# A change to a kernel

A Trainium2 kernel in Tile. Each change is traced through the code before it is run; then its result is given, and at the end why.

## The inputs

From the reference program:

~~~python
D_MODEL = 2048
BATCH = 1
SEQ = 256
DEPTH = 2
GRID_W = 64
CTX_LEN = 256
N_MIXERS = 2
N_RET_LAYERS = (DEPTH + 1) // 2
N_ATTN_LAYERS = DEPTH // 2
RET_HEADS = 8
RET_DK = D_MODEL // RET_HEADS
RET_DV = 2 * RET_DK
RET_CHUNK = 128
RET_QK_W = RET_HEADS * RET_DK
RET_V_W = RET_HEADS * RET_DV
RET_IN = 2 * RET_QK_W + 2 * RET_V_W
ATTN_HEADS = 16
ATTN_KV_HEADS = 4
ATTN_HEAD_DIM = D_MODEL // ATTN_HEADS
ATTN_GROUP = ATTN_HEADS // ATTN_KV_HEADS
WINDOW = 128
ATTN_BLOCK = 128
ATTN_Q_W = ATTN_HEADS * ATTN_HEAD_DIM
ATTN_KV_W = ATTN_KV_HEADS * ATTN_HEAD_DIM
ATTN_IN = 2 * ATTN_Q_W + 2 * ATTN_KV_W
ROPE_BASE = 10000.0
EPS = 1e-6
NEG_INF = -1e30
DEPTH_2 = 1
MEM_LEN = 256
HEAD_DIM = 128
MOBA_HEADS = 8
MOBA_BLOCK = 256
MOBA_TOPK = 3
MOBA_Q_CHUNK = 16
DIL_CONFIGS = ((128, 1), (512, 4), (2048, 16))
DIL_HEADS_PER_GROUP = 4
MEM_HEADS = 4
MEM_HEAD_DIM = 256
ROPE_THETA = 10000.0
RMS_EPS = 1e-6
NEG = -1e30
N_BRANCH = 3
W_A = MOBA_HEADS * HEAD_DIM
def setup_inputs(seed=0):
    out = dict(first_inputs(seed))
    for name, value in second_inputs(seed + 1).items():
        if name != "x":
            out[name + "_2"] = value
    return out
def setup_inputs(seed=0):
    import zlib
    import numpy as np
    out = dict(_drawn_inputs(seed))
    spreads = {}
    factors = {'ada_b': 5.337,
     'ret_norm_gain': 2.804,
     'attn_q_gain': 8.0,
     'attn_k_gain': 8.0,
     'attn_sink': 8.0,
     'norm_in_g_2': 6.421,
     'norm_mem_g_2': 8.0}
    for name, (base, spread) in spreads.items():
        noise = np.random.default_rng([zlib.crc32(name.encode()), seed]).standard_normal(out[name].shape)
        drawn = base * np.exp(spread * noise) if base else spread * noise
        out[name] = __import__('jax').numpy.asarray(drawn.astype(out[name].dtype))
    for name, factor in factors.items():
        out[name] = (out[name] * factor).astype(out[name].dtype)
    return out
~~~

## The kernel

This version passes the check below. Parts that the changes do not touch are left out, as marked.

~~~python
from collections import deque
from contextlib import ExitStack
import numpy as np
import concourse.bass as bass
import concourse.tile as tile
from concourse import mybir
from concourse._compat import with_exitstack
F16 = mybir.dt.float16
F32 = mybir.dt.float32
F32R = mybir.dt.float32r
AF = mybir.ActivationFunctionType
ALU = mybir.AluOpType
AX = mybir.AxisListType
P = 128
D = 2048
NT = 256
# ... lines 17 to 19 left out
C_ID = 0
C_RROPE = 128
C_AROPE = C_RROPE + 1024
C_SROPE = C_AROPE + 512
C_MWIN = C_SROPE + 512
# ... lines 25 to 30 left out
def _constants():
# ... lines 32 to 57 left out
    def mask(ok):
        return np.where(ok, f(0), f(NEG)).astype(f).reshape(P, -1)
    cst[:, C_MWIN : C_MWIN + 512] = mask(np.abs(d) <= 128)
    cst[:, C_MCAUS : C_MCAUS + 512] = mask(d >= 0)
    for g, (w, r) in enumerate(((128, 1), (512, 4), (2048, 16))):
        o = C_MDIL + g * 512
        cst[:, o : o + 512] = mask((d >= 0) & (d <= w) & (d % r == 0))
# ... lines 65 to 67 left out
    iot = np.stack([np.maximum(r, 0), np.maximum(-r, 0), 128 + u - p, 384 - u + p], 1)
    return cst, iot.reshape(P, -1).astype(np.float16)
class Unit:
    def __init__(self, pieces):
        self.pieces = pieces
        self.raw = None
class Step:
# ... lines 75 to 80 stand in the diff
    nc = tc.nc
    V, S, PE, G, SY = nc.vector, nc.scalar, nc.tensor, nc.gpsimd, nc.sync
    cp = ctx.enter_context(tc.tile_pool(name="cp", bufs=1))
    rg = ctx.enter_context(tc.tile_pool(name="rg", bufs=1))
    tp = ctx.enter_context(tc.tile_pool(name="tp", bufs=1))
    wp = ctx.enter_context(tc.tile_pool(name="wp", bufs=3))
    ps_g = ctx.enter_context(tc.tile_pool(name="ps_g", bufs=8, space=bass.MemoryType.PSUM))
    dp = ctx.enter_context(tc.tile_pool(name="dp", bufs=1, space=bass.MemoryType.DRAM))
    ctx.enter_context(tc.manual_schedule())
    cnt = [0]
    def nm(s):
        cnt[0] += 1
        return f"{s}_{cnt[0]}"
    def reg(i, shape, dt=F32):
        return rg.tile([P] + list(shape), dt, tag=f"c{i}", name=nm(f"c{i}"))
    def et(shape=(512,), dt=F32):
        return tp.tile([P] + list(shape), dt, tag="e", name=nm("e"), bufs=4)
    def bt(shape=(512,), dt=F32):
        return tp.tile([P] + list(shape), dt, tag="b", name=nm("b"), bufs=5)
    def rrt(shape, dt=F32):
        return tp.tile([P] + list(shape), dt, tag="rr", name=nm("rr"))
    def iot_(shape, dt=F32):
        return tp.tile([P] + list(shape), dt, tag="io", name=nm("io"))
    def st(shape):
        return tp.tile([P] + list(shape), F32, tag="s", name=nm("s"), bufs=12)
    def pg(shape=(512,)):
        return ps_g.tile([P] + list(shape), F32, tag="g", name=nm("g"))
    def pa(shape=(512,)):
        return ps_g.tile([P] + list(shape), F32, tag="g", name=nm("a"))
    def const(shape, name, dt=F32):
        return cp.tile([P] + list(shape), dt, tag=name, name=name)
    def f32(ap):
        return ap.bitcast(F32)
    def split(src, H, L):
        S.copy(H, src)
        V.tensor_sub(L, src, f32(H))
    def mm3(ps, a, b, start, stop):
        PE.matmul(ps, a[0], b[0], start=start, stop=False)
        PE.matmul(ps, a[0], b[1], start=False, stop=False)
        PE.matmul(ps, a[1], b[0], start=False, stop=stop)
    bgq = deque()
    steps = []
    def pump(n):
        while n and bgq:
            try:
                next(bgq[0])
                n -= 1
            except StopIteration:
                bgq.popleft()
    def drain():
        while bgq:
            pump(1)
    flags = set()
    def drain_until(flag):
        while flag not in flags:
            pump(1)
    def ada_unit(W, r0, c0, fn):
        steps.append(Step(Unit([(0, 512, W[r0 : r0 + 512, c0 : c0 + 512])]), None, fn))
    def gemm(W, units, cols, mode, prov, done, nt=2, interleave=None, narrow=False):
        box = {}
        mine = []
        nm_ = 4 if mode == "B" else nt
        nk = 4 * len(units)
        pack = 2 if mode == "B" and narrow else 1
        def make(hs, u, half):
            def fn(wH, wL):
                if hs == 0:
                    box["ps"] = []
                for m in range(nm_):
                    if hs == 0:
                        if pack == 1:
                            box["ps"].append(pg())
                        elif m % 2 == 0:
                            bank = pg([2, NT])
                            box["ps"] += [bank[:, 0], bank[:, 1]]
                    ps = box["ps"][m]
                    head, tail = m % pack == 0, m % pack == pack - 1
                    for q in range(2):
                        kt = 4 * u + 2 * half + q
                        first = hs == 0 and q == 0
                        last = hs * 2 + q == nk - 1
                        if mode == "B":
                            w = (wH[:, q, m * P : m * P + P], wL[:, q, m * P : m * P + P])
                            pieces = prov(kt)
                            for H, L, o, n in pieces:
                                mm3(ps[:, o : o + n], w, (H, L), first and head and o == 0, last and tail and o == pieces[-1][2])
                        else:
                            mm3(ps, prov(kt, m), (wH[:, q], wL[:, q]), first, last)
                if hs * 2 + 2 == nk:
                    done(box["ps"])
            return fn
        hs = 0
        for u in units:
            un = Unit([(o, n, W[u * 512 : u * 512 + 512, c0 : c0 + n]) for o, (c0, n) in _offs(cols)])
            for half in range(2):
                s = Step(un, half, make(hs, u, half))
                steps.append(s)
                mine.append(s)
                hs += 1
            if interleave:
                interleave()
        return mine
    def _offs(cols):
        o, r = 0, []
        for c0, n in cols:
            r.append((o, (c0, n)))
# ... lines 187 to 202 stand in the diff
        rows(v2, 48 * l, A["ada_b"][l], 48)
    rows(v2, 96, A["attn_q_gain"][0], 1)
# ... lines 205 to 219 stand in the diff
    V.memset(one32, 1.0)
    ones = const([P], "ones", F32R)
    V.tensor_copy(ones, one32)
    one64 = et([64])
    V.memset(one64, 0.0)
    V.memset(one64[:, 32:33], 1.0)
    sel = const([64], "sel", F32R)
    V.tensor_copy(sel, one64)
    cT = const([KT, 32], "cT")
    V.memset(cT, 0.0)
    vec1 = const([96], "vec1")
    vec2 = const([98], "vec2")
    ngain = vec1[:, 0:32]
    memg = vec1[:, 32:48]
    ing = vec1[:, 48:64]
    retg = vec1[:, 64:96]
    adab = vec2[:, 0:96]
    qgain = vec2[:, 96:97]
    kgain = vec2[:, 97:98]
    tv = pa([P])
    PE.transpose(tv, v1, ident)
# ... lines 241 to 264 stand in the diff
        W = A["ada_w"][l]
        def unit(u):
            def fn(raw):
                if u == 0:
                    box["ps"] = pa()
                for j in range(4):
                    PE.matmul(
# ... lines 272 to 278 left out
                if u == 3:
                    bgq.appendleft(fin())
            return fn
        def fin():
            e = et()
            S.copy(e, box["ps"])
            yield
            yield
            t = pa([4, 4, 32])
            for f in range(4):
                PE.transpose(t[:, f], e[:, f * P : f * P + P], ident)
            m = st([4, 2])
            V.tensor_reduce(m, t[:, :, :, 0:2].rearrange("p f j i -> p f i j"), axis=AX.X, op=ALU.add)
            which, f0 = c // 4, (c % 4) * 4
            b0 = l * 48 + c * 4
            dst = mods[l][which][:, f0 : f0 + 4, :]
            bias = adab[:, b0 : b0 + 4].unsqueeze(2).to_broadcast([P, 4, 2])
            if which == 1:
                gb = ngain[:, l * 16 + f0 : l * 16 + f0 + 4].unsqueeze(2).to_broadcast([P, 4, 2])
                V.tensor_tensor(m, m, bias, op=ALU.add)
                V.scalar_tensor_tensor(dst, m, 1.0, gb, op0=ALU.add, op1=ALU.mult)
            else:
                V.tensor_tensor(dst, m, bias, op=ALU.add)
            if after:
                after()
        return [lambda u=u: ada_unit(W, u * 512, c * 512, unit(u)) for u in range(4)]
    mkD = dp.tile([8, P, NT], F32, name="mkD")
    mvD = dp.tile([2, P, 1024], F32, name="mvD")
    xD = dp.tile([4, P, 4, 512], F32, name="xD")
    yD = dp.tile([8, P, 4, 512], F32, name="yD")
# ... lines 309 to 359 stand in the diff
            for t in range(4):
                PE.transpose(ps[:, t * P : t * P + P], xn[t][:, f * P : f * P + P], ident)
            if f % 2:
                S.copy(xT[f // 4][:, f % 4], ps)
            else:
                V.tensor_copy(xT[f // 4][:, f % 4], ps)
            if f % 4 == 3:
                G.dma_start(xD[f // 4], xT[f // 4])
            yield
    xH, xL = [None] * 4, [None] * 4
    def gen_h(j):
        xH[j] = reg(j, [4, 512], F32R)
        xL[j] = reg(4 + j, [4, 512], F32R)
        sh, sc, _ = mods[0]
        for k in range(4):
            kt = 4 * j + k
            t = et()
            V.tensor_tensor(t, xT[j][:, k], rb0, op=ALU.mult)
            for i in range(2):
# ... lines 379 to 390 stand in the diff
            prov=lambda kt: [(mH[kt // 8][:, kt % 8], mL[kt // 8][:, kt % 8], 0, NT)], done=done, narrow=True,
        )
    def mem_v(c):
# ... lines 394 to 400 stand in the diff
            prov=lambda kt, m: (
                mH[kt // 8][:, kt % 8, m * P : m * P + P],
                mL[kt // 8][:, kt % 8, m * P : m * P + P],
            ),
            done=done,
        )
    rW = A["ret_w_in"][0]
    iot = iot_([4, 384], F16)
    G.dma_start(iot.rearrange("p a b -> p (a b)"), A["iota"])
    def load_rrope():
        R["rope"] = rrt([2, 2, NT])
        G.dma_start(R["rope"].rearrange("p a b c -> p (a b c)"), A["consts"][:, C_RROPE : C_RROPE + 1024])
    def xprov(kt):
        return [(xH[kt // 4][:, kt % 4], xL[kt // 4][:, kt % 4], 0, 512)]
    def xprovA(kt, m):
# ... lines 416 to 429 left out
                V.tensor_tensor(raw, ps[m][:, 0:NT], R["rope"][:, 0, m % 2], op=ALU.mult)
                V.tensor_tensor(sw, sw, R["rope"][:, 1, m % 2], op=ALU.mult)
# ... lines 432 to 452 left out
    def ret_S(h):
# ... lines 454 to 462 left out
        V.tensor_tensor(G1, G1, G2, op=ALU.add)
# ... lines 464 to 466 left out
        for t in range(2):
# ... lines 468 to 478 left out
            raw = bt()
            V.scalar_tensor_tensor(raw[:, 0:NT], ps[:, 0:NT], 0.0625, G1[:, u0 : u0 + NT], op0=ALU.mult, op1=ALU.mult)
            V.scalar_tensor_tensor(raw[:, NT:512], ps[:, NT:512], 0.0625, E[:, u0 : u0 + NT], op0=ALU.mult, op1=ALU.mult)
            split(raw, PH[:, t * 512 : t * 512 + 512], PL[:, t * 512 : t * 512 + 512])
            yield
        ps = pa([2, NT])
# ... lines 485 to 490 left out
                    d == 0,
                    d == 1,
                )
        raw = bt()
        for t in range(2):
            u0 = P - P * t
# ... lines 497 to 510 stand in the diff
    def ret_PV(h):
        vH, vL, PH, PL = R["vH"], R["vL"], R["PH"], R["PL"]
        o = R["o"] = reg(13, [4, 512])
        acc = None
        for j in range(4):
            ps = pa()
# ... lines 517 to 533 left out
            S.copy(o[:, j], ps)
            sq = bt()
            S.activation(sq, ps, AF.Square)
            if acc is None:
                acc = sq
            else:
                V.tensor_tensor(acc, acc, sq, op=ALU.add)
            yield
        R["r"] = yield from sum_bc(acc, 512, 512)
        yield
    def ret_Y(h):
# ... lines 545 to 547 left out
            V.tensor_tensor(o[:, j], o[:, j], sg[:, j], op=ALU.mult)
            if j % 2:
                yield
        G.dma_start(yD[h], o)
        yield
    def at(step, fn):
# ... lines 554 to 588 stand in the diff
            t = part[name] = reg(region, [4, 512])
            for m in range(4):
                S.copy(t[:, m], ps[m])
        return done
    def part_in(name, done):
        def f(ps):
            for m in range(4):
                V.tensor_tensor(ps[m], ps[m], part[name][:, m], op=ALU.add)
            done(ps)
        return f
    def qk_cols(h):
        return [(h * 256, 256), (2048 + h * 256, 256)]
    def v_cols(h):
# ... lines 602 to 619 stand in the diff
    for h in range(8):
        if h:
            gemm(rW, range(4), qk_cols(h), "B", xprov, ret_qk_done(h), interleave=sp)
            gemm(rW, range(4), v_cols(h), "A", xprovA, ret_v_done(h), nt=4, interleave=sp)
        gemm(rW, range(4), g_cols(h), "B", xprov, ret_g_done(h), interleave=sp)
    oW = A["ret_w_out"][0]
    yH, yL = [None] * 4, [None] * 4
    X1 = {}
    ystage = deque()
# ... lines 629 to 631 left out
    def y_load(kt):
        e = (rrt if (kt // 2) % 2 == 0 else iot_)([2, 512])
        G.dma_start(e, yD[kt // 4][:, kt % 4 : kt % 4 + 2])
        ystage.append(e)
    def y_split(kt):
# ... lines 637 to 640 left out
        split(ystage.popleft(), yH[h][:, j : j + 2], yL[h][:, j : j + 2])
    def y_prefetch(base, kt0):
        gem = [s for s in steps if s.half is not None]
        for i in range(8):
            kt = kt0 + 2 * i
            b = gem[gem.index(base) + i - 2]
            at(b, lambda kt=kt: y_split(kt))
            b = gem[gem.index(base) + i - 4]
            b.post.append(lambda kt=kt: y_load(kt))
    def x1_alloc():
        drain()
        X1["l"] = [reg(8, [8, NT]), reg(9, [8, NT])]
        X1["c"] = [reg(10, [8, NT]), reg(11, [8, NT])]
        for q in range(4):
            f0 = (q % 2) * 4
            G.dma_start(X1["l"][q // 2][:, f0 : f0 + 4], xD[q][:, :, 0:NT])
            G.dma_start(X1["c"][q // 2][:, f0 : f0 + 4], xD[q][:, :, NT:512])
# ... lines 658 to 679 stand in the diff
            if c == 0:
                y_prefetch(mine[0], 16 * half)
                if half == 0:
                    at(mine[6], x1_alloc)
    while adaq:
        adaq.popleft()()
# ... lines 686 to 713 stand in the diff
        ]
    def h1pl(kt):
        return h1p(kt)[:1]
    def h1pA(kt, m):
        k = "lc"[m // 2]
        s = slice((m % 2) * P, (m % 2) * P + P)
        return (h1["H"][k][kt // 8][:, kt % 8, s], h1["L"][k][kt // 8][:, kt % 8, s])
    T = {}
    def rope_sw(dst, src, w):
        for a in range(0, P, 2 * w):
# ... lines 724 to 746 stand in the diff
            V.tensor_tensor(e[:, 0], e[:, 0], T["rope"][:, 1], op=ALU.mult)
            V.tensor_tensor(k, k, T["rope"][:, 0], op=ALU.mult)
            V.tensor_tensor(k, k, e[:, 0], op=ALU.add)
            split(kr[:, m], kH[:, m], kL[:, m])
            yield
    def at_v_done(ps):
        T["vH"] = reg(14, [4, 512], F32R)
# ... lines 754 to 770 stand in the diff
            s = slice(2 * i, 2 * i + 2)
            split(qr[:, 1, s], sq[:, 0, s], sq[:, 1, s])
        yield
        yield
        ps = pa([NT])
        for h in range(4):
            for i in range(2):
                PE.matmul(ps[0:32], sel[:, 32 - h : 64 - h], sq[:, i, h], start=h + i == 0, stop=h + i == 4)
        e = et([NT])
        S.copy(e[0:32], ps[0:32])
        sw = [et([2, NT]), et([2, NT])]
        for i in range(2):
            s = slice(2 * i, 2 * i + 2)
            rope_sw(sw[i], qr[:, 0, s], 32)
        yield
        ps = pa([2, 32])
        for t in range(2):
            PE.transpose(ps[:, t], e[0:32, t * P : t * P + P], ident[0:32, 0:32])
        rq = st([2, 4])
        S.activation(rq, ps[:, :, 0:4], AF.Sqrt, scale=1.0 / P, bias=epsb)
        V.reciprocal(rq, rq)
        V.tensor_scalar(rq, rq, SCALE, None, op0=ALU.mult)
        yield
        qHL = reg(11, [2, 4, NT], F32R)
        for h in range(4):
            w = sw[h // 2][:, h % 2]
            q = qr[:, 0, h]
            G.tensor_tensor(w, w, T["rope"][:, 1], op=ALU.mult)
            G.tensor_tensor(q, q, T["rope"][:, 0], op=ALU.mult)
            G.tensor_tensor(q, q, w, op=ALU.add)
            if h % 2:
# ... lines 802 to 808 stand in the diff
            lambda h: [(T["kH"][:, g], T["kL"][:, g])],
            lambda h, t: (T["vH"][:, t, g * P : g * P + P], T["vL"][:, t, g * P : g * P + P]),
            512, 1,
            lambda h, i: rq[:, i, h : h + 1],
            T["mask"],
            lambda h: g * 4 + h,
            lambda h, j: T["go"][:, 1, h],
            9,
        )
    def attend(nh, qf, kf, vf, nk, nd, scale, mask, sink, of, ptreg):
# ... lines 819 to 825 left out
        def scores(h):
            mx = st([2])
            qs, ks = qf(h), kf(h)
            if nk == NT:
                sb, pb = bt([2, NT]), pa([2, NT])
# ... lines 831 to 833 left out
            for i in range(2):
# ... lines 835 to 837 left out
                if nk > NT:
                    sc = scale(h, i)
# ... lines 840 to 854 left out
        def softmax(h):
# ... lines 856 to 859 left out
            if sink is not None:
                es = st([2])
# ... lines 862 to 896 left out
    def at_g_done(g):
        def done(ps):
            for m in range(4):
                S.activation(T["go"][:, 0, m], ps[m][:, 0:NT], AF.Silu)
            bgq.append(at_y(g))
        return done
    def at_y(g):
        if g == 0:
            Y1["H"] = [reg(4, [8, NT], F32R), reg(5, [8, NT], F32R)]
            Y1["L"] = [reg(6, [8, NT], F32R), reg(7, [8, NT], F32R)]
        o = T["go"][:, 1]
        for i in range(2):
            s = slice(2 * i, 2 * i + 2)
            V.tensor_tensor(o[:, s], o[:, s], T["go"][:, 0, s], op=ALU.mult)
# ... lines 911 to 926 stand in the diff
    gt1 = mods[1][2]
    def out1_done(c):
        def done(ps):
            if c == 0:
                drain()
                X2["T"] = [reg(12, [8, NT]), reg(13, [8, NT])]
                for i in range(2):
                    G.dma_start(X2["T"][i], x1D[i])
                X2["H"] = [reg(0, [8, NT], F32R), reg(1, [8, NT], F32R)]
                X2["L"] = [reg(2, [8, NT], F32R), reg(3, [8, NT], F32R)]
            for m in range(4):
                f = c * 4 + m
                x = X2["T"][f // 8][:, f % 8]
                V.scalar_tensor_tensor(x, ps[m][:, 0:NT], gt1[:, f, 0:1], x, op0=ALU.mult, op1=ALU.add)
                H, L = X2["H"][f // 8][:, f % 8], X2["L"][f // 8][:, f % 8]
                S.activation(H, x, AF.Copy, scale=ing[:, f : f + 1])
                V.scalar_tensor_tensor(L, x, ing[:, f : f + 1], f32(H), op0=ALU.mult, op1=ALU.subtract)
            for m in range(4):
                f = c * 4 + m
                x = X2["T"][f // 8][:, f % 8]
                sq = et([NT]) if f else bt([NT])
                S.activation(sq, x, AF.Square)
# ... lines 949 to 951 left out
                    V.tensor_tensor(X2["acc"], X2["acc"], sq, op=ALU.add)
# ... lines 953 to 955 left out
    def x2_norm():
# ... lines 957 to 959 left out
        rm = rrt([2, 2, NT])
# ... lines 961 to 963 left out
            V.tensor_tensor(X2["rope"][:, i], X2["rope"][:, i], rb, op=ALU.mult)
# ... lines 965 to 977 left out
        r = st([2])
        V.tensor_reduce(r, q, axis=AX.X, op=ALU.add)
        S.activation(r, r, AF.Sqrt, scale=1.0 / D, bias=epsb)
        X2["rc"] = const([2], "rc2")
        V.reciprocal(X2["rc"], r)
        yield
    pW = A["attn_w_out"][0]
    for c in range(4):
        mine = gemm(pW, range(4), [(c * 512, 512)], "B", y1p, out1_done(c), narrow=True)
        if c == 0:
            at(mine[6], drain)
    bW = A["w_in_2"][0]
    def h2p(kt):
        return [(X2["H"][kt // 8][:, kt % 8], X2["L"][kt // 8][:, kt % 8], 0, NT)]
    def h2pA(kt, m):
        s = slice(m * P, m * P + P)
        return (X2["H"][kt // 8][:, kt % 8, s], X2["L"][kt // 8][:, kt % 8, s])
    B = {}
    def rope_done(name, region):
        def done(ps):
            if name == "q":
                drain()
            t = B[name] = reg(region, [2, 4, NT], F32R)
# ... lines 1001 to 1013 stand in the diff
            t = B[name] = reg(region, [2, 2, 512], F32R)
            for m in range(2):
                H, L = t[:, 0, m], t[:, 1, m]
                rc = X2["rc"][:, m : m + 1]
                S.activation(H, ps[m], AF.Copy, scale=rc)
                V.scalar_tensor_tensor(L, ps[m], rc, f32(H), op0=ALU.mult, op1=ALU.subtract)
# ... lines 1020 to 1022 left out
    def gate_done(func, name, then=None):
        def done(ps):
            if func == AF.Sigmoid:
                drain()
            t = B[name] = iot_([4, NT])
            for m in range(4):
                V.tensor_tensor(t[:, m], ps[m][:, 0:NT], X2["rb"], op=ALU.mult)
# ... lines 1030 to 1034 left out
    def load_mask(o):
        m = B["mask"] = X2["mask"]
# ... lines 1037 to 1053 left out
            V.scalar_tensor_tensor(s[:, h], ps, SCALE, B["mask"], op0=ALU.mult, op1=ALU.add)
# ... lines 1055 to 1117 left out
    def qm_done(c):
        def done(ps):
            drain()
# ... lines 1121 to 1193 left out
    M = {}
# ... lines 1195 to 1200 left out
    def proj_done(c, i):
        def done(ps):
# ... lines 1203 to 1205 left out
            acc = M["acc"]
# ... lines 1207 to 1219 left out
    for c in range(4):
        for i, (o, W, n, pr) in enumerate(
            ((15360, A["w_proj_m_2"][0], 2, ymp), (13312, A["w_proj_b_2"][0], 1, ybp), (11264, A["w_proj_a_2"][0], 2, yap))
        ):
            gemm(bW, range(4), [(o + c * 512, 512)], "B", h2p, gate_done(AF.Sigmoid, "gate"), narrow=True)
            gemm(W, range(n), [(c * 512, 512)], "B", pr, proj_done(c, i), narrow=True)
            if c == 0 and i == 0:
                steps[-2 * n].pre.append(lambda: drain())
# ... lines 1228 to 1231 left out
    def fin_done(c):
        def done(ps):
# ... lines 1234 to 1243 left out
            if c == 3:
                r, r2 = st([2]), st([2])
# ... lines 1246 to 1259 left out
    units = []
# ... lines 1261 to 1274 left out
    def split_to(n, last):
        while state[0] < min(n, len(products)):
# ... lines 1277 to 1280 left out
            H = wp.tile([P, 2, 512], F32R, tag="wH", name=nm("wH"))
            L = wp.tile([P, 2, 512], F32R, tag="wL", name=nm("wL"))
            split(s.unit.raw[:, 2 * s.half : 2 * s.half + 2], H, L)
            s.w = (H, L)
            state[0] += 1
    for i, s in enumerate(steps):
        if stop is not None and i >= stop:
# ... lines 1288 to 1290 left out
        if s.half is not None:
            state[1] += 1
        split_to(state[1] + 2, u + 2)
        for f in s.pre:
            f()
        if s.half is None:
            s.fn(s.unit.raw)
        else:
            s.fn(*s.w)
# ... lines 1300 to 1306 stand in the diff
_INS = [
    'x', 'c', 'ctx', 'c_ctx', 'norm_gain', 'ada_w', 'ada_b', 'ret_w_in', 'ret_decay_logit_fwd',
    'ret_decay_logit_bwd', 'ret_norm_gain', 'ret_w_out', 'attn_w_in', 'attn_q_gain', 'attn_k_gain',
    'attn_sink', 'attn_w_out', 'mem_2', 'norm_in_g_2', 'norm_mem_g_2', 'w_in_2', 'w_mem_kv_2',
    'w_proj_a_2', 'w_proj_b_2', 'w_proj_m_2', 'w_out_2', 'norm_final_g_2',
]
_OUTS = [((1, 256, 2048), 'float32')]
def kernel(**inputs):
# ... lines 1315 to 1317 left out
    from concourse import mybir as _mybir
    from concourse.bass_utils import run_bass_kernel_spmd as _run
    nc = _bacc.Bacc("TRN2", target_bir_lowering=False, num_devices=1)
    arrays, args = {}, {}
    def add(name, a):
        arrays[f"in_{name}_dram"] = a
        args[name] = nc.dram_tensor(f"in_{name}_dram", a.shape, _mybir.dt.from_np(a.dtype), kind="ExternalInput").ap()
    for name in _INS:
        add(name, _np.ascontiguousarray(inputs[name]))
    cst, iot = _constants()
    add("consts", cst)
# ... lines 1329 to 1335 left out
~~~

## The check

Each version is built for the chip and then run in the instruction-level simulator with its race detector on. The run must end, and the outputs must be finite and agree with the reference within bounds. A version can fail by a data race, a semaphore race, a deadlock, NaN or inf, wrong values, a read of memory that it has not written, or a refusal by the build. The simulator fills memory that was never written with NaN and refuses most reads of bytes that still belong to an earlier tile. Tile gives a tile its slot at its first write; tiles of one tag take their slots in the order in which the code first writes them, while other ready work may be reordered; a deadlock over slots is found when the kernel is built.

## Change 1, to the kernel above

~~~diff
--- before.py
+++ after.py
@@ -75,6 +75,7 @@
     def __init__(self, unit, half, fn):
         self.unit, self.half, self.fn = unit, half, fn
         self.pre, self.post = [], []
+        self.rate = 1
         self.w = None
 @with_exitstack
 def kernel_body(ctx: ExitStack, tc: tile.TileContext, A: dict, out: bass.AP, tap=None, stop=None):
@@ -187,16 +188,21 @@
             o += n
         return r
     ident = const([P], "ident")
-    SY.dma_start(ident, A["consts"][:, C_ID : C_ID + P])
-    v1 = tp.tile([P, P], F32, tag="b", name="v1", bufs=5)
-    v2 = tp.tile([P, P], F32, tag="b", name="v2", bufs=5)
+    v1 = bt([P])
+    v2 = bt([P])
     def rows(t, r0, ap, n):
-        SY.dma_start(t[r0 : r0 + n, :], ap.rearrange("(r p) -> r p", p=P))
+        S.dma_start(t[r0 : r0 + n, :], ap.rearrange("(r p) -> r p", p=P))
     rows(v1, 0, A["c"][0], 16)
     rows(v1, 16, A["c_ctx"], 16)
+    rows(v1, 64, A["norm_mem_g_2"], 16)
+    SY.dma_start(ident, A["consts"][:, C_ID : C_ID + P])
+    nat = [reg(i, [D]) for i in (0, 1)]
+    xn = [reg(i, [D]) for i in (2, 3, 6, 7)]
+    for t in range(2):
+        for k in range(2):
+            SY.dma_start(nat[t][:, k * 1024 : k * 1024 + 1024], A["mem_2"][0, t * P : t * P + P, k * 1024 : k * 1024 + 1024])
     for l in range(2):
         rows(v1, 32 + 16 * l, A["norm_gain"][l], 16)
-    rows(v1, 64, A["norm_mem_g_2"], 16)
     rows(v1, 80, A["norm_in_g_2"][0], 16)
     rows(v1, 96, A["ret_norm_gain"][0], 32)
     for l in range(2):
@@ -205,15 +211,9 @@
     rows(v2, 97, A["attn_k_gain"][0], 1)
     sinkb = const([16], "sinkb")
     lg = const([16], "lg")
-    SY.dma_start(sinkb, A["attn_sink"].to_broadcast([P, 16]))
-    SY.dma_start(lg[:, 0:8], A["ret_decay_logit_fwd"].to_broadcast([P, 8]))
-    SY.dma_start(lg[:, 8:16], A["ret_decay_logit_bwd"].to_broadcast([P, 8]))
-    nat = [reg(i, [D]) for i in (0, 1)]
-    xn = [reg(i, [D]) for i in (2, 3, 6, 7)]
-    for t in range(2):
-        G.dma_start(nat[t], A["mem_2"][0, t * P : t * P + P, :])
-    for t in range(4):
-        G.dma_start(xn[t], A["x" if t < 2 else "ctx"][0, (t % 2) * P : (t % 2) * P + P, :])
+    S.dma_start(sinkb, A["attn_sink"].to_broadcast([P, 16]))
+    S.dma_start(lg[:, 0:8], A["ret_decay_logit_fwd"].to_broadcast([P, 8]))
+    S.dma_start(lg[:, 8:16], A["ret_decay_logit_bwd"].to_broadcast([P, 8]))
     epsb = const([1], "epsb")
     V.memset(epsb, EPS)
     one32 = et([P])
@@ -241,24 +241,29 @@
     for i in range(2):
         S.activation(cT[:, :, i], tv[:, 16 * i : 16 * i + 16], AF.Silu)
     V.tensor_copy(vec1, tv[:, 32:128])
-    tv2 = pa([P])
-    PE.transpose(tv2[:, 0:98], v2[0:98, :], ident[0:98, 0:98])
-    V.tensor_copy(vec2, tv2[:, 0:98])
-    a0, a1, a2, a3 = et([16]), et([16]), et([16]), et([16])
-    V.tensor_scalar(a0, lg, -1.0, None, op0=ALU.mult)
-    V.tensor_tensor(a0, a0, lg, op=ALU.max)
-    S.activation(a0, a0, AF.Exp, scale=-1.0)
-    V.tensor_scalar(a1, a0, 2.0, None, op0=ALU.add)
-    V.reciprocal(a1, a1)
-    V.tensor_tensor(a0, a0, a1, op=ALU.mult)
-    V.tensor_tensor(a1, a0, a0, op=ALU.mult)
-    V.tensor_scalar(a2, a1, 1.0 / 15, 1.0 / 13, op0=ALU.mult, op1=ALU.add)
-    for k in (11, 9, 7, 5, 3, 1):
-        V.tensor_tensor(a2, a2, a1, op=ALU.mult)
-        V.tensor_scalar(a2, a2, 1.0 / k, None, op0=ALU.add)
-    V.tensor_tensor(a2, a2, a0, op=ALU.mult)
-    V.tensor_scalar(a3, lg, 0.0, None, op0=ALU.min)
-    V.scalar_tensor_tensor(lg, a2, -2.0, a3, op0=ALU.mult, op1=ALU.add)
+    def gen_vectors():
+        tv2 = pa([P])
+        PE.transpose(tv2[:, 0:98], v2[0:98, :], ident[0:98, 0:98])
+        V.tensor_copy(vec2, tv2[:, 0:98])
+        yield
+        log_sigmoid()
+        yield
+    def log_sigmoid():
+        a0, a1, a2, a3 = et([16]), et([16]), et([16]), et([16])
+        V.tensor_scalar(a0, lg, -1.0, None, op0=ALU.mult)
+        V.tensor_tensor(a0, a0, lg, op=ALU.max)
+        S.activation(a0, a0, AF.Exp, scale=-1.0)
+        V.tensor_scalar(a1, a0, 2.0, None, op0=ALU.add)
+        V.reciprocal(a1, a1)
+        V.tensor_tensor(a0, a0, a1, op=ALU.mult)
+        V.tensor_tensor(a1, a0, a0, op=ALU.mult)
+        V.tensor_scalar(a2, a1, 1.0 / 15, 1.0 / 13, op0=ALU.mult, op1=ALU.add)
+        for k in (11, 9, 7, 5, 3, 1):
+            V.tensor_tensor(a2, a2, a1, op=ALU.mult)
+            V.tensor_scalar(a2, a2, 1.0 / k, None, op0=ALU.add)
+        V.tensor_tensor(a2, a2, a0, op=ALU.mult)
+        V.tensor_scalar(a3, lg, 0.0, None, op0=ALU.min)
+        V.scalar_tensor_tensor(lg, a2, -2.0, a3, op0=ALU.mult, op1=ALU.add)
     mods = [[const([KT, 2], f"mod{l}{j}") for j in range(3)] for l in range(2)]
     def ada_chunk(l, c, after=None):
         box = {}
@@ -309,51 +314,55 @@
     x1D = dp.tile([2, P, 8, NT], F32, name="x1D")
     mH = [reg(12, [8, NT], F32R), reg(13, [8, NT], F32R)]
     mL = [reg(14, [8, NT], F32R), reg(15, [8, NT], F32R)]
-    def row_rstd(tiles, n, name):
-        q = const([n, 4], name)
+    def row_sums(tile_, q):
+        for k in range(4):
+            j = et()
+            S.activation(j, tile_[:, k * 512 : k * 512 + 512], AF.Square, accum_out=q[:, k : k + 1])
+    def row_rstd(r, q, n):
+        t = st([n])
+        V.tensor_reduce(t, q, axis=AX.X, op=ALU.add)
+        S.activation(t, t, AF.Sqrt, scale=1.0 / D, bias=epsb)
+        V.reciprocal(r, t)
+    def spread_rows(dst, r, n):
+        ps = pa()
         for t in range(n):
-            for k in range(4):
-                j = et()
-                S.activation(j, tiles[t][:, k * 512 : k * 512 + 512], AF.Square, accum_out=q[:, t, k : k + 1])
-        r = st([n])
-        V.tensor_reduce(r, q, axis=AX.X, op=ALU.add)
-        S.activation(r, r, AF.Sqrt, scale=1.0 / D, bias=epsb)
-        r2 = st([n])
-        V.reciprocal(r2, r)
-        return r2
-    def gen_mem():
-        r = row_rstd(nat, 2, "mq")
-        for t in range(2):
-            V.tensor_scalar(nat[t], nat[t], r[:, t : t + 1], None, op0=ALU.mult)
-        yield
-        for f2 in range(8):
-            ps = pa([2, NT])
-            for i in range(2):
-                f = 2 * f2 + i
-                for t in range(2):
-                    PE.transpose(ps[:, i, t * P : t * P + P], nat[t][:, f * P : f * P + P], ident)
-            for i in range(2):
-                f = 2 * f2 + i
-                H, L = mH[f // 8][:, f % 8], mL[f // 8][:, f % 8]
-                S.activation(H, ps[:, i], AF.Copy, scale=memg[:, f : f + 1])
-                V.scalar_tensor_tensor(L, ps[:, i], memg[:, f : f + 1], f32(H), op0=ALU.mult, op1=ALU.subtract)
-            if f2 == 7:
-                flags.add("mem")
-            yield
-    xT = [reg(i, [4, 512]) for i in (8, 9, 10, 11)]
-    rb0 = rrt([512])
-    def gen_x():
-        r = row_rstd(xn, 4, "xq")
-        dg = []
-        for t in range(4):
             d_ = bt([P])
             V.tensor_scalar(d_, ident, r[:, t : t + 1], None, op0=ALU.mult)
-            dg.append(d_)
-        yield
-        ps = pa()
+            PE.matmul(ps[:, t * P : t * P + P], f32(ones), d_, start=True, stop=True)
+        S.copy(dst, ps[:, 0 : n * P])
+    rbs = rrt([2, 512])
+    rb0, rbm = rbs[:, 0], rbs[:, 1, 0:NT]
+    rcm = const([2], "rcm")
+    for f2 in range(8):
+        ps = pa([2, NT])
+        for i in range(2):
+            f = 2 * f2 + i
+            for t in range(2):
+                PE.transpose(ps[:, i, t * P : t * P + P], nat[t][:, f * P : f * P + P], ident)
+        for i in range(2):
+            f = 2 * f2 + i
+            H, L = mH[f // 8][:, f % 8], mL[f // 8][:, f % 8]
+            S.activation(H, ps[:, i], AF.Copy, scale=memg[:, f : f + 1])
+            V.scalar_tensor_tensor(L, ps[:, i], memg[:, f : f + 1], f32(H), op0=ALU.mult, op1=ALU.subtract)
+    def gen_mem():
+        q = const([2, 4], "mq")
+        for t in range(2):
+            row_sums(nat[t], q[:, t])
+            yield
+        row_rstd(rcm, q, 2)
+        yield
+        spread_rows(rbm, rcm, 2)
+        yield
+    xT = [reg(i, [4, 512]) for i in (8, 9, 10, 11)]
+    def gen_x():
+        q = const([4, 4], "xq")
         for t in range(4):
-            PE.matmul(ps[:, t * P : t * P + P], f32(ones), dg[t], start=True, stop=True)
-        S.copy(rb0, ps)
+            row_sums(xn[t], q[:, t])
+            yield
+        r = st([4])
+        row_rstd(r, q, 4)
+        yield
+        spread_rows(rb0, r, 4)
         yield
         for f in range(16):
             ps = pa()
@@ -379,12 +388,14 @@
                 h = t[:, i * NT : i * NT + NT]
                 V.tensor_scalar(h, h, sc[:, kt, i : i + 1], sh[:, kt, i : i + 1], op0=ALU.mult, op1=ALU.add)
             split(t, xH[j][:, k], xL[j][:, k])
+            if k == 3:
+                flags.add(f"h{j}")
             yield
     def mem_k(c):
         def done(ps):
             for m in range(4):
                 e = et([NT])
-                S.copy(e, ps[m][:, 0:NT])
+                V.tensor_tensor(e, ps[m], rbm, op=ALU.mult)
                 G.dma_start(mkD[c * 4 + m], e)
         return dict(
             W=A["w_mem_kv_2"][0], cols=[(c * 512, 512)], mode="B",
@@ -394,7 +405,7 @@
         def done(ps):
             for m in range(2):
                 e = et()
-                S.copy(e, ps[m])
+                S.activation(e, ps[m], AF.Copy, scale=rcm[:, m : m + 1])
                 G.dma_start(mvD[m][:, c * 512 : c * 512 + 512], e)
         return dict(
             W=A["w_mem_kv_2"][0], cols=[(1024 + c * 512, 512)], mode="A",
@@ -497,14 +508,14 @@
             V.scalar_tensor_tensor(raw[:, t * NT : t * NT + NT], ps[:, t], 0.0625, E[:, u0 : u0 + NT], op0=ALU.mult, op1=ALU.mult)
         split(raw, PH[:, 1024:1536], PL[:, 1024:1536])
         yield
-    def sum_bc(acc, n, w):
+    def sum_bc(acc, n, w, r=None):
         aH, aL = bt([w], F32R), bt([w], F32R)
         split(acc, aH, aL)
         yield
         ps = pa([w])
         PE.matmul(ps, ones, aH, start=True, stop=False)
         PE.matmul(ps, ones, aL, start=False, stop=True)
-        r = bt([w])
+        r = bt([w]) if r is None else r
         S.activation(r, ps, AF.Sqrt, scale=1.0 / n, bias=epsb)
         V.reciprocal(r, r)
         return r
@@ -554,35 +565,30 @@
         step.pre.append(fn)
     ada0 = [ada_chunk(0, c) for c in range(12)]
     ada1 = [ada_chunk(1, c) for c in range(12)]
-    def run_now(lst):
-        for f in lst:
-            f()
     bgq.append(gen_mem())
-    bgq.append(gen_x())
-    def spread(queue, every=1):
-        k = [0]
-        def f():
-            k[0] += 1
-            if queue and k[0] % every == 0:
-                queue.popleft()()
+    bgq.append(gen_vectors())
+    def spread(queue):
+        def f(n=1):
+            for _ in range(n):
+                if queue:
+                    queue.popleft()()
         return f
-    def ada_pair(j):
-        return deque(ada0[4 + j] + ada0[j])
     def queue_h(j):
         bgq.append(gen_h(j))
-    q0, q1 = ada_pair(0), ada_pair(1)
-    for _ in range(8):
-        q0.popleft()()
-    s0 = len(steps)
-    gemm(units=range(4), interleave=spread(q1), **mem_k(0))
-    steps[s0].pre.append(lambda: drain_until("mem"))
-    gemm(units=range(4), interleave=spread(q1), **mem_k(1))
-    gemm(units=range(4), **mem_v(0))
-    gemm(units=range(4), **mem_v(1))
-    s1 = len(steps)
-    steps[s1 - 16].pre.append(lambda: queue_h(0))
-    steps[s1 - 8].pre.append(lambda: queue_h(1))
-    q2, q3 = ada_pair(2), ada_pair(3)
+    def x_load(t):
+        SY.dma_start(xn[t], A["x" if t < 2 else "ctx"][0, (t % 2) * P : (t % 2) * P + P, :])
+    aq = deque(f for c in (4, 0, 5, 1, 6, 2, 7, 3) for f in ada0[c])
+    sp = spread(aq)
+    mine = []
+    for kw in (mem_k(0), mem_k(1), mem_v(0), mem_v(1)):
+        mine += gemm(units=range(4), interleave=sp, **kw)
+    for t in range(4):
+        at(mine[4 + 2 * t], lambda t=t: x_load(t))
+    at(mine[13], lambda: bgq.append(gen_x()))
+    at(mine[18], lambda: queue_h(0))
+    at(mine[31], lambda: queue_h(1))
+    for s in steps:
+        s.rate = 2
     part = {}
     def part_out(name, region):
         def done(ps):
@@ -602,18 +608,18 @@
         return [(4096 + h * 512, 512)]
     def g_cols(h):
         return [(8192 + h * 512, 512)]
-    for _ in range(4):
-        q2.popleft()()
+    sp(4)
     s2 = len(steps)
-    gemm(rW, range(0, 2), qk_cols(0), "B", xprov, part_out("qk", 13), interleave=lambda: run_now([q2.popleft(), q2.popleft()]))
-    steps[s2].pre.append(lambda: drain())
-    gemm(rW, range(0, 2), v_cols(0), "A", xprovA, part_out("v", 12), nt=4, interleave=lambda: run_now([q3.popleft(), q3.popleft()]))
-    steps[-1].post.append(lambda: queue_h(2))
-    while q3:
-        q3.popleft()()
+    gemm(rW, range(0, 2), qk_cols(0), "B", xprov, part_out("qk", 13), interleave=lambda: sp(4))
+    at(steps[s2], drain)
+    steps[s2 + 5].post.append(lambda: queue_h(2))
+    w2 = iter((3, 1))
+    gemm(rW, range(0, 2), v_cols(0), "A", xprovA, part_out("v", 12), nt=4, interleave=lambda: sp(next(w2)))
+    steps[-1].post.append(lambda: queue_h(3))
     s3 = len(steps)
     gemm(rW, range(2, 4), qk_cols(0), "B", xprov, part_in("qk", ret_qk_done(0)))
-    steps[s3].pre.append(lambda: (drain(), queue_h(3), drain(), load_rrope()))
+    at(steps[s3], lambda: drain_until("h2"))
+    at(steps[s3 + 2], lambda: (drain_until("h3"), drain(), load_rrope()))
     gemm(rW, range(2, 4), v_cols(0), "A", xprovA, part_in("v", ret_v_done(0)), nt=4)
     adaq = deque(x for c in ada0[8:12] + ada1 for x in c)
     sp = spread(adaq)
@@ -658,22 +664,48 @@
     gt0 = mods[0][2]
     def out0_done(c, half):
         def done(ps):
-            for m in range(4):
-                f = c * 4 + m
-                for i, k in enumerate("lc"):
-                    x = X1[k][f // 8][:, f % 8]
+            xs = {k: [X1[k][(c * 4 + m) // 8][:, (c * 4 + m) % 8] for m in range(4)] for k in "lc"}
+            def add(i, k):
+                for m in range(4):
+                    f = c * 4 + m
                     V.scalar_tensor_tensor(
-                        x, ps[m][:, i * NT : i * NT + NT], gt0[:, f, i : i + 1], x, op0=ALU.mult, op1=ALU.add
+                        xs[k][m], ps[m][:, i * NT : i * NT + NT], gt0[:, f, i : i + 1], xs[k][m], op0=ALU.mult, op1=ALU.add
                     )
+            def sums(i, k):
+                if c == 0 and i == 0:
+                    X1["acc"] = bt([2, NT])
+                for m in range(4):
+                    a = X1["acc"][:, i]
+                    if c + m == 0:
+                        S.activation(a, xs[k][m], AF.Square)
+                    else:
+                        sq = et([NT])
+                        S.activation(sq, xs[k][m], AF.Square)
+                        V.tensor_tensor(a, a, sq, op=ALU.add)
+            add(0, "l")
+            if half and c == 3:
+                sqrt_table()
+                sums(0, "l")
+                g = h1_norm(0, "l")
+                next(g)
+                add(1, "c")
+                for _ in g:
+                    pass
+                for kt in range(4):
+                    h1_make(kt, 0, "l")
+                sums(1, "c")
+                for i in range(2):
+                    G.dma_start(x1D[i], X1["l"][i])
+                bgq.append(h1_norm(1, "c"))
+            else:
+                add(1, "c")
                 if half:
-                    sq = et() if f else bt()
-                    for i, k in enumerate("lc"):
-                        S.activation(sq[:, i * NT : i * NT + NT], X1[k][f // 8][:, f % 8], AF.Square)
-                    if f == 0:
-                        X1["acc"] = sq
-                    else:
-                        V.tensor_tensor(X1["acc"], X1["acc"], sq, op=ALU.add)
+                    sums(0, "l")
+                    sums(1, "c")
         return done
+    def sqrt_table():
+        d_ = st([1])
+        S.activation(d_, epsb, AF.Sqrt)
     for half in range(2):
         for c in range(4):
             mine = gemm(oW, range(4 * half, 4 * half + 4), [(c * 512, 512)], "B", yprov, out0_done(c, half), interleave=sp)
@@ -686,28 +718,21 @@
     aW = A["attn_w_in"][0]
     h1 = {}
     SCALE = P ** -0.5
-    def h1_begin():
-        drain()
-        h1["H"] = {"l": [reg(0, [8, NT], F32R), reg(1, [8, NT], F32R)], "c": [reg(4, [8, NT], F32R), reg(5, [8, NT], F32R)]}
-        h1["L"] = {"l": [reg(2, [8, NT], F32R), reg(3, [8, NT], F32R)], "c": [reg(6, [8, NT], F32R), reg(7, [8, NT], F32R)]}
-        for i in range(2):
-            G.dma_start(x1D[i], X1["l"][i])
-        g = sum_bc(X1["acc"], D, 512)
-        try:
-            while True:
-                next(g)
-        except StopIteration as e:
-            h1["r"] = e.value
-        for kt in range(4):
-            h1_make(kt)
-    def h1_make(kt):
+    def h1_norm(i, k):
+        if i == 0:
+            h1["r"] = bt([2, NT])
+            h1["H"], h1["L"] = {}, {}
+        o = 4 * i
+        h1["H"][k] = [reg(o, [8, NT], F32R), reg(o + 1, [8, NT], F32R)]
+        h1["L"][k] = [reg(o + 2, [8, NT], F32R), reg(o + 3, [8, NT], F32R)]
+        yield from sum_bc(X1["acc"][:, i], D, NT, h1["r"][:, i])
+        yield
+    def h1_make(kt, i, k):
         sh, sc, _ = mods[1]
-        t = et()
-        for i, k in enumerate("lc"):
-            h = t[:, i * NT : i * NT + NT]
-            V.tensor_tensor(h, X1[k][kt // 8][:, kt % 8], h1["r"][:, i * NT : i * NT + NT], op=ALU.mult)
-            V.tensor_scalar(h, h, sc[:, kt, i : i + 1], sh[:, kt, i : i + 1], op0=ALU.mult, op1=ALU.add)
-            split(h, h1["H"][k][kt // 8][:, kt % 8], h1["L"][k][kt // 8][:, kt % 8])
+        h = et([NT])
+        V.tensor_tensor(h, X1[k][kt // 8][:, kt % 8], h1["r"][:, i], op=ALU.mult)
+        V.tensor_scalar(h, h, sc[:, kt, i : i + 1], sh[:, kt, i : i + 1], op0=ALU.mult, op1=ALU.add)
+        split(h, h1["H"][k][kt // 8][:, kt % 8], h1["L"][k][kt // 8][:, kt % 8])
     def h1p(kt):
         return [
             (h1["H"][k][kt // 8][:, kt % 8], h1["L"][k][kt // 8][:, kt % 8], i * NT, NT) for i, k in enumerate("lc")
@@ -724,23 +749,20 @@
             S.copy(dst[a : a + w], src[a + w : a + 2 * w])
             S.copy(dst[a + w : a + 2 * w], src[a : a + w])
     def at_k_done(ps):
-        rm = rrt([2, 2, NT])
-        T["rope"], T["mask"] = rm[:, 0], rm[:, 1]
-        G.dma_start(T["rope"].rearrange("p a b -> p (a b)"), A["consts"][:, C_AROPE : C_AROPE + 512])
-        G.dma_start(T["mask"].rearrange("p a b -> p (a b)"), A["consts"][:, C_MWIN : C_MWIN + 512])
-        kr = T["kr"] = reg(8, [4, 512])
-        ks = T["ks"] = reg(9, [4, 512])
+        kr = T["kr"] = reg(9, [4, 512])
         for m in range(4):
-            S.activation(kr[:, m], ps[m], AF.Copy, scale=kgain)
-            S.activation(ks[:, m], ps[m], AF.Square)
+            S.copy(kr[:, m], ps[m])
         bgq.append(at_k())
     def at_k():
-        kr, ks = T["kr"], T["ks"]
+        kr = T["kr"]
         kH = T["kH"] = reg(12, [4, 512], F32R)
         kL = T["kL"] = reg(13, [4, 512], F32R)
         for m in range(4):
-            r = yield from sum_bc(ks[:, m], P, 512)
-            V.tensor_tensor(kr[:, m], kr[:, m], r, op=ALU.mult)
+            sq = bt()
+            S.activation(sq, kr[:, m], AF.Square)
+            r = yield from sum_bc(sq, P, 512)
+            V.scalar_tensor_tensor(kr[:, m], kr[:, m], kgain, r, op0=ALU.mult, op1=ALU.mult)
+            yield
             e = et([2, NT])
             rope_sw(e[:, 0], kr[:, m, 0:NT], 32)
             k = kr[:, m, 0:NT]
@@ -754,17 +776,25 @@
         T["vL"] = reg(15, [4, 512], F32R)
         for m in range(4):
             split(ps[m], T["vH"][:, m], T["vL"][:, m])
+        bgq.append(at_core(0))
     def at_q_done(g):
         def done(ps):
             drain()
+            if g == 0:
+                rm = rrt([2, 2, NT])
+                T["rope"], T["mask"] = rm[:, 0], rm[:, 1]
+                G.dma_start(T["rope"].rearrange("p a b -> p (a b)"), A["consts"][:, C_AROPE : C_AROPE + 512])
+                G.dma_start(T["mask"].rearrange("p a b -> p (a b)"), A["consts"][:, C_MWIN : C_MWIN + 512])
             T["go"] = reg(8, [2, 4, NT])
             qr = T["qr"] = reg(10, [2, 4, NT])
             for m in range(4):
                 S.activation(qr[:, 0, m], ps[m][:, 0:NT], AF.Copy, scale=qgain)
                 S.activation(qr[:, 1, m], ps[m][:, 0:NT], AF.Square)
-            bgq.append(at_core(g))
+            if g:
+                bgq.append(at_prep(g))
+                bgq.append(at_core(g))
         return done
-    def at_core(g):
+    def at_prep(g):
         qr = T["qr"]
         sq = reg(11, [2, 4, NT], F32R)
         for i in range(2):
@@ -802,7 +832,10 @@
                 s = slice(h - 1, h + 1)
                 split(qr[:, 0, s], qHL[:, 0, s], qHL[:, 1, s])
         yield
-        yield
+        T["q"], T["rq"] = qHL, rq
+        yield
+    def at_core(g):
+        qHL, rq = T["q"], T["rq"]
         yield from attend(
             4,
             lambda h: [(qHL[:, 0, h], qHL[:, 1, h])],
@@ -911,16 +944,25 @@
             f = g * 4 + 2 * i
             split(o[:, s], Y1["H"][f // 8][:, f % 8 : f % 8 + 2], Y1["L"][f // 8][:, f % 8 : f % 8 + 2])
             yield
-    base = len(steps)
-    gemm(aW, range(4), [(2048, 512)], "B", h1p, at_k_done)
-    at(steps[base], h1_begin)
+    def at_g(g):
+        gemm(aW, range(4), [(3072 + g * 512, 512)], "B", h1pl, at_g_done(g), narrow=True)
+    def at_q(g):
+        return gemm(aW, range(4), [(g * 512, 512)], "B", h1pl, at_q_done(g), narrow=True)
+    mine = at_q(0)
+    mine += gemm(aW, range(4), [(2048, 512)], "B", h1p, at_k_done)
     for i in range(6):
         for q in range(2):
-            steps[base + i].pre.append(lambda kt=4 + 2 * i + q: h1_make(kt))
+            at(mine[i], lambda kt=4 + 2 * i + q: h1_make(kt, 0, "l"))
+    at(mine[3], drain)
+    for i in range(8):
+        for q in range(2):
+            at(mine[3 + i], lambda kt=2 * i + q: h1_make(kt, 1, "c"))
+    mine[10].post.append(lambda: bgq.append(at_prep(0)))
     gemm(aW, range(4), [(2560, 512)], "A", h1pA, at_v_done, nt=4)
-    for g in range(4):
-        gemm(aW, range(4), [(g * 512, 512)], "B", h1pl, at_q_done(g), narrow=True)
-        gemm(aW, range(4), [(3072 + g * 512, 512)], "B", h1pl, at_g_done(g), narrow=True)
+    at_g(0)
+    for g in range(1, 4):
+        at_q(g)
+        at_g(g)
     X2 = {}
     def y1p(kt):
         return [(Y1["H"][kt // 8][:, kt % 8], Y1["L"][kt // 8][:, kt % 8], 0, NT)]
@@ -1001,13 +1043,18 @@
             bgq.appendleft(rope_evac(ps, t))
         return done
     def rope_evac(ps, t):
-        for m in range(4):
-            e = et([2, NT])
-            rope_sw(e[:, 0], ps[m][:, 0:NT], 64)
-            V.tensor_tensor(e[:, 1], ps[m][:, 0:NT], X2["rope"][:, 0], op=ALU.mult)
-            V.tensor_tensor(e[:, 0], e[:, 0], X2["rope"][:, 1], op=ALU.mult)
-            V.tensor_tensor(e[:, 1], e[:, 1], e[:, 0], op=ALU.add)
-            split(e[:, 1], t[:, 0, m], t[:, 1, m])
+        es = [None] * 4
+        for m in range(6):
+            if m >= 2:
+                split(es[m - 2][:, 1], t[:, 0, m - 2], t[:, 1, m - 2])
+            if 1 <= m < 5:
+                e, p = es[m - 1], ps[m - 1]
+                V.tensor_tensor(e[:, 1], p, X2["rope"][:, 0], op=ALU.mult)
+                V.tensor_tensor(e[:, 0], e[:, 0], X2["rope"][:, 1], op=ALU.mult)
+                V.tensor_tensor(e[:, 1], e[:, 1], e[:, 0], op=ALU.add)
+            if m < 4:
+                es[m] = et([2, NT])
+                rope_sw(es[m][:, 0], ps[m], 64)
             yield
     def v2_done(name, region, then=None):
         def done(ps):
@@ -1300,7 +1347,7 @@
         load_to(u + 4)
         for f in s.post:
             f()
-        pump(1)
+        pump(s.rate)
     drain()
     if tap:
         tap(locals())
~~~

### Trace

1. The diff, hunk by hunk.
 - `Step` gains `rate`, and the main loop calls `pump(s.rate)`.
 - `v1`, `v2` come from `bt` (tag b, 5 slots). Row, sink and decay loads move to the Scalar queue. `nat` (c0, c1) loads in halves on Sync. The `xn` loads leave the preamble.
 - `vec2` and the log-sigmoid of `lg` move into the generator `gen_vectors`.
 - `row_rstd` is divided into `row_sums` and `row_rstd`, and `spread_rows` takes over the diagonal tiles, the ones matmul and the copy that stood in `gen_x`. `rbs` (tag rr) holds `rb0` and `rbm`; `rcm` is a new const. `mH`/`mL` are filled unnormalised, and `mem_k`/`mem_v` apply `rbm`/`rcm`.
 - `gen_h` sets flags `h{j}`. `sum_bc` takes an optional `r`.
 - The opening schedule is rewritten: `aq`, `sp`, `x_load`, `queue_h` positions.
 - `out0_done`, `h1_norm` and `h1_make` are done per stream. The attention order becomes q0, k, v, with `at_prep` and `at_core` separated. `rope_evac` is software-pipelined.

2. `v1` rows: 0–15 c, 16–31 c_ctx, 32–63 norm_gain, 64–79 mem gain, 80–95 in gain, 96–127 ret gain. All 128 rows precede `PE.transpose(tv, v1, ident)` in the code. `v2` is read inside `gen_vectors`. Before that, `gen_mem` takes two b tiles `d_`, so v1, v2, d, d occupy 4 of 5 slots. Closed.

3. Is `vec2` written before the first `fin` reads `adab`? `bgq` starts as [gen_mem, gen_vectors], with 4 and 2 yields. The opening steps have rate 2, and `pump` counts only successful `next` calls, so six yields are used by step index 2. The first `fin` is queued at index 11 (step 5 gives the layout). Closed by that count.

4. `rbm` and `rcm`: `row_rstd(rcm, q, 2)` and `spread_rows(rbm, rcm, 2)` are traced by index 1, and `mem_k(0)`'s `done` comes at index 10. `V.tensor_tensor(e, ps[m], rbm)` has one PSUM and one SBUF input, each [128, 256], since narrow packing gives `bank[:, 0]`. In `spread_rows` each matmul has `start=True` on its own columns. The Trainium skill's PSUM page says that this clears bits and not data, so earlier columns keep their values. Closed.

5. Layout of the opening schedule. In `gemm`, each unit appends two half steps and then calls `interleave()`, which pops one ada step. Each of the four gemms is therefore G G A G G A G G A G G A, 12 steps. For `mine[i]`, with g = i//8 and l = i%8, the step index is 12g + l + l//2. `aq` runs chunks 4, 0, 5, 1, 6, 2, 7, 3, four units each, so the `u == 3` ada steps are index 11 (chunk 4), 23 (chunk 0), 35 (chunk 5) and 47 (chunk 1). Each does `bgq.appendleft(fin())`.

6. What `gen_h(j)` needs: `sh, sc, _ = mods[0]`, with `sc[:, kt, ...]` and `sh[:, kt, ...]` for kt = 4j..4j+3. In `fin`, `which, f0 = c // 4, (c % 4) * 4`. So h0 needs chunks 0 and 4, and h1 needs chunk 5 (`mods[0][1][:, 4:8]`) and chunk 1 (`mods[0][0][:, 4:8]`).

7. Question: does each `gen_h` run after its chunks' `fin`? For h0: `mine[18]` has g=2, l=2, index 27. Chunk 0's `fin` is put at the front at 23, makes its two yields there and ends at 24. h0 is appended at the back three steps later. That order closes h0.

8. For h1: `at(mine[31], lambda: queue_h(1))`; `mine[31]` has g=3, l=7, index 46. Chunk 1's last unit is index 47, one step later. The only protection left would be backlog in front of h1, so the backlog is counted.
 - `gen_x` is appended at `mine[13]`, index 19, when `bgq` is empty (chunk 4's `fin` ended at 12). It has 4 + 1 + 1 + 16 = 22 yields.
 - Index 19 to 22: yields 1–8. Index 23: chunk 0's `fin` takes both pumps. Index 24: `fin` ends without being counted, and `gen_x` makes yields 9, 10. Index 25 to 30: yields 11–22.
 - Index 31: `gen_x` stops, and `gen_h(0)` makes k = 0, 1. Index 32: k = 2, 3. Index 33: it stops and the queue is empty.
 - Index 35: chunk 5's `fin` makes two yields; index 36 finishes it. The queue is empty from 36 on.

9. At index 46 the pre hook appends `gen_h(1)` to an empty queue. The step's `fn` runs, then `pump(2)`. The first `next` handles k = 0, kt = 4: `V.tensor_scalar(h, h, sc[:, kt, i : i + 1], sh[:, kt, i : i + 1], ...)`. `sc[:, 4]` was written at index 36. `sh[:, 4, 0:1]` belongs to `mods[0][0][:, 4:8]`, whose only writer is chunk 1's `fin`; that generator is not created until index 47, and its write comes at its third `next`. The second pump does k = 1, kt = 5, the same way.

10. Is there any other writer of `mods[0][0]`? It is `const([KT, 2], "mod00")`, with no memset in the printed code; chunk 0 wrote only columns 0:4. Tile orders accesses as traced, so the later write becomes a write after this read and cannot supply it. The main loop's left-out lines precede the pre hooks; what is printed shows `fn` then `pump(s.rate)` per step. The backlog would have to be 13 steps longer to hide the gap, so a small miscount does not change this.

11. The later positions, for contrast: `steps[s2 + 5].post` is after G G A A A A, on chunk 2's last unit, so `fin` is already at the front before h2 is appended. `steps[-1].post` after `w2` (3, then 1) sits on chunk 3's last unit likewise. Both hold; h1's hook alone sits one step before its chunk's last unit.

12. Later hunks, briefly. `load_rrope` reuses tag rr after `drain_until("h3")` and `drain()`, so the reads of `rbs` are already traced. In `rope_evac`, at trip m=2 `split(es[0])` comes first and es[2] is made after it; at most three e tiles are live. `h1_norm(1, "c")` takes c4–c7 from the y halves; `mine[3]` drains it before `h1_make(kt, 1, "c")`, since hooks run in the order appended. No earlier failure appears there.

13. Weighing: the one certain fault is the read of `sh[:, 4]` and `sh[:, 5]` by `gen_h(1)` at index 46, ahead of their only writer. It is fixed by trace order, so it holds on every schedule. Those bytes were never written; the NaN would then pass into `xH[1]`/`xL[1]` and everything after, but the unwritten read is met first. The forecast is a failure by a read of unwritten memory.

Verdict before the run: it reads memory that it has not written, or goes out of bounds (chance of passing: 4 in 100).

### Result

The version read memory that it had not written, or went out of bounds.

~~~text
RuntimeError: Attempt to read data for sbuf tensor mod00_124 (id: 25) accessed memory that's uninitialized
~~~

## Trying a fix

Step 9 found this fault: `mod00_124` in the message is `mods[0][0]`, read by `gen_h(1)` before chunk 1's `fin` writes it. The repair must queue `gen_h(1)` behind that `fin`; a post hook on chunk 1's last ada step does so.

~~~diff
--- before.py
+++ after.py
@@ -587,5 +587,5 @@
     at(mine[13], lambda: bgq.append(gen_x()))
     at(mine[18], lambda: queue_h(0))
-    at(mine[31], lambda: queue_h(1))
+    steps[-1].post.append(lambda: queue_h(1))
     for s in steps:
         s.rate = 2
~~~

At that line `steps[-1]` is index 47, the sixteenth ada step. Its `fn` puts `fin` at the front before the post hook appends `gen_h(1)` at the back. Chunk 6's `fin` may interrupt, harmlessly, and the `drain` before `steps[s2]` finishes `xH[1]` and `xL[1]` before their use. No region or slot count changes. The h2 and h3 hooks already follow this pattern. The remaining risk is a later fault that the first one hid. Chance of passing: 88 in 100.

The patched version passed the check.

The run confirms that `gen_h(1)`, queued at index 47, finds its shift written; the patched version was not run on a chip. The patch cures the fault. It gives up one step of head start, and with it the two pumps of index 46; the rest of the change stays. A pre hook on `steps[s2 - 4]`, the first step after chunk 1's last unit, would also do. The unchanged hunks passed only together, so none is proven alone.

## Why change 1 failed

The rule is in the code's trace order: a generator's read must be traced after its writer, since a later write is ordered after the read and cannot supply it. In the kernel before the change, `spread(q1)` ran all eight units of chunks 5 and 1 during the two `mem_k` gemms, and `queue_h(1)` came later, at `steps[s1 - 8]`. A chip would be harmed too, since it would use leftover bytes as the shift (not run).

The trace in hindsight. The forecast before the first run was right, by the right cause. Steps 8 to 10 decided it, and they hold. In step 12, "from the y halves" rests on left-out lines. The tile name in the message confirms the shift, not the scale; the passing run of the patched version closes the doubts of steps 2 to 4 and 12 for the simulator only.

To carry over. When a change moves the step that queues a background generator, or the rate at which generators are pumped, count the step at which every producer of its operands is queued, and check that any backlog relied on still exists there.
